# A change to a kernel

A Trainium2 kernel in raw Bass. Each change is traced through the code before it is run; then its result is given, and at the end why.

## The inputs

From the reference program:

~~~python
D_MODEL = 2048
BATCH = 1
SEQ = 256
DEPTH = 1
N_ATTN_HEADS = 8
HEAD_DIM = 128
ATTN_WIDTH = N_ATTN_HEADS * HEAD_DIM
POOL_WIDTH = D_MODEL - ATTN_WIDTH
POOL_WINDOWS = (2, 4, 8, 16)
N_POOL_GROUPS = len(POOL_WINDOWS)
POOL_GROUP_DIM = POOL_WIDTH // N_POOL_GROUPS
MIX_WIDTH = ATTN_WIDTH + POOL_WIDTH
IN_PROJ_WIDTH = 3 * ATTN_WIDTH + POOL_WIDTH
MOBA_BLOCK = 256
MOBA_TOPK = 3
Q_CHUNK = 32
ROT_DIM = HEAD_DIM // 4
ROPE_THETA = 500000.0
D_FF = 5632
EPS = 1e-6
NEG_INF = -1e30
MAX_POS_OFFSET = 1024
kernel_name = "hymba_moba_pool_macaron_layer"
_drawn_inputs = setup_inputs
def setup_inputs(seed: int = 0) -> dict:
    key = jax.random.key(seed)
    ks = jax.random.split(key, 20)
    f32 = jnp.float32
    def normal(k, shape, fan_in):
        return jax.random.normal(k, shape, f32) * (fan_in ** -0.5)
    def gain(k, shape):
        return 1.0 + 0.02 * jax.random.normal(k, shape, f32)
    x = jax.random.normal(ks[0], (BATCH, SEQ, D_MODEL), f32)
    offsets = jax.random.randint(ks[1], (BATCH, 1), 0, MAX_POS_OFFSET, dtype=jnp.int32)
    positions = (jnp.arange(SEQ, dtype=jnp.int32)[None, :] + offsets).astype(jnp.int32)
    return {
        "x": x,
        "positions": positions,
        "norm_ffn1": gain(ks[2], (DEPTH, D_MODEL)),
        "w1_gate": normal(ks[3], (DEPTH, D_MODEL, D_FF), D_MODEL),
        "w1_up": normal(ks[4], (DEPTH, D_MODEL, D_FF), D_MODEL),
        "w1_down": normal(ks[5], (DEPTH, D_FF, D_MODEL), D_FF),
        "norm_mix": gain(ks[6], (DEPTH, D_MODEL)),
        "w_in": normal(ks[7], (DEPTH, D_MODEL, IN_PROJ_WIDTH), D_MODEL),
        "pool_w": normal(ks[8], (DEPTH, N_POOL_GROUPS, POOL_GROUP_DIM, POOL_GROUP_DIM), POOL_GROUP_DIM),
        "pool_scale": 1.0 + 0.1 * jax.random.normal(ks[9], (DEPTH, POOL_WIDTH), f32),
        "w_out": normal(ks[10], (DEPTH, MIX_WIDTH, D_MODEL), MIX_WIDTH),
        "norm_ffn2": gain(ks[11], (DEPTH, D_MODEL)),
        "w2_gate": normal(ks[12], (DEPTH, D_MODEL, D_FF), D_MODEL),
        "w2_up": normal(ks[13], (DEPTH, D_MODEL, D_FF), D_MODEL),
        "w2_down": normal(ks[14], (DEPTH, D_FF, D_MODEL), D_FF),
        "norm_final": gain(ks[15], (D_MODEL,)),
    }
def setup_inputs(seed=0):
    import zlib
    import numpy as np
    out = dict(_drawn_inputs(seed))
    spreads = {}
    factors = {'norm_ffn1': 6.471, 'norm_mix': 5.027, 'norm_ffn2': 8.0, 'norm_final': 2.747}
    for name, (base, spread) in spreads.items():
        noise = np.random.default_rng([zlib.crc32(name.encode()), seed]).standard_normal(out[name].shape)
        drawn = base * np.exp(spread * noise) if base else spread * noise
        out[name] = __import__('jax').numpy.asarray(drawn.astype(out[name].dtype))
    for name, factor in factors.items():
        out[name] = (out[name] * factor).astype(out[name].dtype)
    return out
~~~

## The kernel

This version passes the check below. Parts that the changes do not touch are left out, as marked.

~~~python
from contextlib import ExitStack
import numpy as np
import concourse.bass as bass
from concourse import mybir
F32 = mybir.dt.float32
F32R = mybir.dt.float32r
I32 = mybir.dt.int32
ALU = mybir.AluOpType
ACT = mybir.ActivationFunctionType
AX_X = mybir.AxisListType.X
P = 128
D = 2048
S = 256
# ... lines 14 to 25 left out
FT = FF // P
SB = 4
QCOLS = SB * P
GATE_SBS = FF // QCOLS
# ... lines 30 to 56 left out
GATE_PIECES = (GATE_SBS - FAST_SBS) * 2 * SB_PIECES + FAST_SBS * FAST_PIECES
# ... lines 58 to 79 left out
DOWN_COUNT = tuple(len(pieces) for pieces in DOWN_PIECES)
# ... lines 81 to 147 left out
SQ = 32
# ... lines 149 to 162 left out
def layer_kernel(nc, x, positions, norm_ffn1, w1_gate, w1_up, w1_down, norm_mix, w_in, pool_w,
                 pool_scale, w_out, norm_ffn2, w2_gate, w2_up, w2_down, norm_final,
                 c_ident, c_mask, c_ratio, c_freq, out):
    with ExitStack() as ctx:
# ... lines 167 to 195 left out
        turned = at("turned", [P, 2 * SB, SB, SQ], F32, h_at + (FT - SB) * 2 * S * 4)
        squared = at("squared", [P, SB, 2 * SB, SQ], F32, h_at + (FT - 2) * 2 * S * 4)
        last_turned = at("last_turned", [P, 2 * SB, SB, SQ], F32, act_at)
# ... lines 199 to 204 left out
        last_block = at("last_block", [P, SB, S], F32, h_at + (FT - SB) * 2 * S * 4)
        x_block = at("x_block", [P, SB, S], F32, act_at + 12 * 2 * S * 4)
# ... lines 207 to 212 left out
        mix_lo = at("mix_lo", [P, GROUPS, 2, 2 * P], F32R, h_at + (KT + SB) * 2 * S * 4)
        pooled = at("pooled", [P, 2 * GROUPS, 2 * S], F32R, act_at + SB * 2 * S * 4)
# ... lines 215 to 218 left out
        rope_tmp = at("rope_tmp", [P, 2, SB, ROT], F32, pool_at)
# ... lines 220 to 287 left out
        h_turned = sem("h_turned")
        h_hi_ready = sem("h_hi_ready")
        h_ready = sem("h_ready")
# ... lines 291 to 343 left out
        ffns = [
            dict(gate=w1_gate, up=w1_up, down=w1_down, turn=0, first=0, sb=0, norm=0,
                 added=0, fast=0),
            dict(gate=w2_gate, up=w2_up, down=w2_down, turn=FFN_TURNS + MID_TURNS,
                 first=MID_FIRST + MID_PIECES, sb=GATE_SBS, norm=2, added=4 * ROW_BLOCKS,
# ... lines 349 to 353 left out
        def merges_of(f, i):
            return f["sb"] + i
# ... lines 356 to 370 left out
        def net(f):
            return f["sb"] // GATE_SBS
# ... lines 373 to 396 left out
        def _(sp):
# ... lines 398 to 458 left out
            def load_down(f):
                first = f["first"] + GATE_PIECES
                for c, (nb, kc) in enumerate(DOWN_CHUNKS[net(f)]):
                    if c == 1:
                        sp.wait_ge(lo_ready, first - 1)
                    if c in RESTORE_AT:
                        if c == RESTORE_AT[0]:
                            sp.wait_ge(product_ready, f["sb"] + GATE_SBS)
# ... lines 467 to 488 left out
            for f in ffns:
# ... lines 490 to 497 left out
                if f["turn"] == 0:
                    for c in range(4 * MID_TURNS):
                        sb, kc = c // 4, c % 4
# ... lines 501 to 505 left out
                        else:
                            load_wide(w_out, W0_ORDER[kc], (sb - 8) * QCOLS, MID_FIRST, c)
# ... lines 508 to 517 left out
        def _(pe):
# ... lines 519 to 661 left out
            def fast_gate_up(f, i, shift):
                first, fi = fast_first(f, i), f["sb"] + i
                pe.wait_ge(silu_ready, fi)
                for p, name in enumerate(ORDER):
# ... lines 666 to 668 left out
                    if name == "U6":
                        pe.wait_ge(product_ready, fi)
# ... lines 671 to 701 left out
            def down(f):
                first, sb, count = f["first"] + GATE_PIECES, f["sb"] + GATE_SBS, DOWN_COUNT[net(f)]
                chunks, pieces, begun = DOWN_CHUNKS[net(f)], DOWN_PIECES[net(f)], set()
                pe.wait_ge(silu_ready, sb)
                for p, (c, part) in enumerate(pieces):
                    nb, kc = chunks[c]
                    if nb == 0:
                        pe.wait_ge(h_ready, f["sb"] + kc + 1)
                    if nb == "unit" and kc == 0 and part == "F2":
                        pe.wait_ge(product_ready, sb)
# ... lines 712 to 858 left out
        def _(act_e):
# ... lines 860 to 917 left out
            def round_h(n, k, src):
                act_e.wait_ge(h_turned, EXCHANGED * (n + 1))
                act_e.activation(h[:, bass.ds(k, SB), 0:S].rearrange("p k (m j) -> p k m j", j=SQ),
                                 src[:, :, :, :].rearrange("p m k j -> p k m j"),
                                 ACT.Copy).then_inc(h_hi_ready, 1)
# ... lines 923 to 958 left out
                round_forms(f)
                silu(f["first"], f, True)
            def round_forms(f):
                act_e.wait_ge(raw_forms_ready, 2 * (f["fast"] // FAST_SBS + 1))
                act_e.activation(forms[:, 0, :, :, :], raw_forms[:, :, :, :],
                                 ACT.Copy).then_inc(forms_hi_ready, 1)
            def round_fast(turn, first, nth, p, shift):
                name = ORDER[p]
                act_e.wait_ge(piece_used, first + p - SPLIT_SLOTS + 1)
                if name in SUM_FOR:
                    act_e.wait_ge(summed, len(SUMS) * nth + SUMS.index(SUM_FOR[name]) + 1)
                elif name == "T3":
                    act_e.wait_ge(t3_landed, 16 * (nth + 1))
                else:
                    chunk = CHUNK_OF[name][0]
                    act_e.wait_ge(raw_landed[raw_slot(chunk, shift)],
                                  (turn + (2 if chunk in SECOND else 1)) * 16)
                act_e.activation(fast_split(w_hi, p, shift), fast_raw(name, shift),
                                 ACT.Copy).then_inc(hi_ready, 1)
            def copy_p1(first, fi):
                act_e.wait_ge(piece_used, first + ORDER.index("B1") + 1)
                act_e.wait_ge(product_ready, fi)
                act_e.activation(folds[:, 1, :], banks[:, P1_BANK, :],
                                 ACT.Copy).then_inc(p1_copied, 1)
            def silu_fast(merges):
                act_e.wait_ge(folded, merges + 1)
                for t in range(2):
                    ins = act_e.activation(gu[:, t, :], gu[:, t, :], ACT.Silu,
                                           scale=r_col[:, t:t + 1])
                ins.then_inc(silu_ready, 1)
            def fast_gate_up(f, i, shift):
                turn, first, fi = f["turn"] + 2 * i, fast_first(f, i), f["sb"] + i
                nth = f["fast"] + i - 1
                for p, name in enumerate(ORDER):
                    round_fast(turn, first, nth, p, shift)
                    if name == COPY_P1_AT:
                        copy_p1(first, fi)
                    if name == ROUND_FAST_AT:
                        round_h(fi - 1, SB * i - SB, turned)
                silu_fast(merges_of(f, i))
            def round_down(turn, f, first, p):
                c, part = DOWN_PIECES[net(f)][p]
                act_e.wait_ge(raw_landed[c % RAW_SLOTS], (turn + c // RAW_SLOTS + 1) * 16)
                act_e.wait_ge(piece_used, first + p - SPLIT_SLOTS + 1)
                if part in ("F1", "F3"):
                    act_e.wait_ge(row_summed, 4 * unit_count(f, *DOWN_CHUNKS[net(f)][c])
                                  + (2 if part == "F1" else 4))
                act_e.activation(down_split(w_hi, f, p), down_raw(f, p),
                                 ACT.Copy).then_inc(hi_ready, 1)
            def round_row_forms(f, n):
                act_e.wait_ge(raw_row_forms_ready, len(ROW_FORMS_AT) * net(f) + n + 1)
                act_e.activation(row_forms[:, 0, :, 2 * n:2 * n + 2, :], raw_row_forms[:, :, :, :],
                                 ACT.Copy).then_inc(row_forms_hi_ready, 1)
            def copy_row_p1(f, first, second):
                last = (1 + 3 * UNITS, 24 + 2 * UNITS)[second]
                act_e.wait_ge(piece_used, first + DOWN_PIECES[net(f)].index((last, "F0")) + 1)
                if second:
                    act_e.wait_ge(block_squared, 2 * ROW_BLOCKS * 3 + 4)
                else:
                    act_e.wait_ge(raw_row_forms_ready, len(ROW_FORMS_AT) * (net(f) + 1))
                act_e.activation(gu[:, 0, :], banks[:, P1_BANK, :],
                                 ACT.Copy).then_inc(row_p1_copied, 1)
            def down(f):
                turn, first = f["turn"] + GATE_TURNS, f["first"] + GATE_PIECES
                sb = f["sb"] + GATE_SBS
                for p in range(DOWN_COUNT[net(f)]):
                    round_down(turn, f, first, p)
# ... lines 1026 to 1031 stand in the diff
                    if f["turn"] and p == ROW_P1_AT[1]:
                        copy_row_p1(f, first, 1)
                    if f["turn"] and p == 19:
                        act_e.wait_ge(ones_ready, 1)
                        act_e.activation(col_tmp[:, 1, :], ones[:, 0:2],
                                         ACT.Sqrt).then_inc(sqrt_loaded, 1)
                    if f["turn"] == 0 and p in BLOCK_FEEDS:
                        act_e.wait_ge(gains_ready, 2)
                        feed_block(1, BLOCK_FEEDS.index(p))
                    if p in BLOCK_SQUARES[net(f)]:
                        nb = BLOCK_SQUARES[net(f)].index(p)
                        act_e.wait_ge(block_added, f["added"] + 2 * nb + 2)
                        act_e.wait_ge(row_folded, 8 * (folds_before(f, nb == 2 and net(f)) + 1))
                        square_block(f["norm"] + 1, nb)
            def last_rows(t):
                if t == 0:
                    act_e.wait_ge(block_squared, 2 * ROW_BLOCKS * 4 - 2)
                for n, cols in enumerate(LAST_HALVES):
                    act_e.wait_ge(last_added, 2 * t + n + 1)
                    act_e.activation(gu[:, t, n * S:(n + 1) * S], xr[:, t, cols], ACT.Square,
                                     accum_out=block_sums[:, t, ROW_BLOCKS - 1 + n:ROW_BLOCKS + n])\
                         .then_inc(last_squared, 1)
                act_e.wait_ge(sqrt_loaded, 1)
                act_e.wait_ge(last_squared, 2 * t + 2)
                act_e.wait_ge(sum_begun, 2 + t)
                act_e.activation(col_tmp[:, 0, t:t + 1], block_sums[:, t, ROW_BLOCKS:], ACT.Sqrt,
                                 bias=early_sum[:, t:t + 1]).then_inc(roots_ready, 1)
                act_e.wait_ge(r_ready, 4 + t)
                act_e.wait_ge(block_gained, 2 * ROW_BLOCKS - 2)
                for cols in SCALED_BY_ACT:
                    act_e.activation(out_rows[:, t, cols], out_rows[:, t, cols], ACT.Copy,
                                     scale=r_col[:, t:t + 1]).then_inc(row_scaled_act, 1)
            def middle():
                for p in range(MID_PIECES):
                    round_piece(MID_TURN, MID_FIRST, p)
                    if p == 4:
                        for dst, src in (
                            (pool_w_sb[:, :, :, :], pool_w.rearrange("g (c p) d -> p g c d", p=P)),
                            (mask[:, 0:P], c_mask[:, 0:P]),
                            (mask[:, P:3 * P], c_mask[:, S:2 * S]),
                            (ratio[:, :, :], c_ratio.rearrange("p (g t) -> p g t", g=GROUPS)),
                            (freq[:, :, :], c_freq.rearrange("(o a) r -> o a r", o=1)
                             .broadcast_to((P, 2, ROT))),
                            (pos[:, 0:1], positions[:, 0:P].rearrange("o (p a) -> (o p) a", a=1)),
                            (pos[:, 1:2], positions[:, P:S].rearrange("o (p a) -> (o p) a", a=1)),
                        ):
                            act_e.dma_start(dst, src).then_inc(mixconst_landed, 16)
                    if p == LAST_FEED_AT:
                        feed_block(1, 3, last_block)
                    if p == SQUARE_AT:
                        act_e.wait_ge(block_added, 2 * ROW_BLOCKS)
                        square_block(1, 3)
                    if p == 10:
                        square_roots(1)
                        act_e.wait_ge(trig_step, TRIG_STEPS)
                        act_e.activation(sin[:, :, :], trig[:, 1, :, :], ACT.Sin).then_inc(sines_ready, 1)
                        act_e.activation(cos[:, :, :], trig[:, 2, :, :], ACT.Sin).then_inc(sines_ready, 1)
                    for s in range(4):
                        if p == ROW_ENDS[QK_BLOCKS[s]] + 3:
                            scale_rows(s)
                    if p in (ROW_ENDS[V0] + 3, ROW_ENDS[V1] + 3):
                        vb = 0 if p == ROW_ENDS[V0] + 3 else 1
                        act_e.wait_ge(piece_used, MID_FIRST + ROW_ENDS[V_BLOCKS[vb]])
                        act_e.wait_ge(r_ready, 2)
                        for t in range(2):
                            act_e.activation(v[:, t, vb * QCOLS:(vb + 1) * QCOLS],
                                             banks[:, ROW_BANKS[V_BLOCKS[vb]] + t, :], ACT.Copy,
# ... lines 1099 to 1171 left out
        def _(dve):
            def split_piece(first, p):
# ... lines 1174 to 1176 left out
                dve.tensor_tensor(w_lo[:, s, :], raw[:, (p // 2) % RAW_SLOTS, off:off + PIECE],
                                  w_hi[:, s, :].bitcast(F32), ALU.subtract).then_inc(lo_ready, 1)
            def split_tile(p, k):
                dve.wait_ge((tile_hi_ready, hi_ready)[k], p + 1)
                w, off = slice(k * QCOLS, (k + 1) * QCOLS), p * PIECE + k * QCOLS
                dve.tensor_tensor(w_lo[:, p, w], raw[:, 0, off:off + QCOLS],
                                  w_hi[:, p, w].bitcast(F32),
                                  ALU.subtract).then_inc((tile_lo_ready, lo_ready)[k], 1)
            def feed_pair(norm, k, srcs):
                dve.wait_ge(act_hi_ready, norm * KT + k + 2)
                for j, src in enumerate(srcs):
                    dve.scalar_tensor_tensor(
                        act[:, k + j, S:2 * S], src, gains[:, norm * KT + k + j:norm * KT + k + j + 1],
                        act[:, k + j, 0:S].bitcast(F32), ALU.mult, ALU.subtract).then_inc(act_ready, 1)
# ... lines 1191 to 1193 left out
            def turn_squares(dst, src, first, count):
                for m in range(first, first + count):
                    i, j = m // SB, m % SB
                    rows, cols = slice(j * SQ, (j + 1) * SQ), slice(i * SQ, (i + 1) * SQ)
                    ins = dve.transpose(
                        dst[cols, :, :].rearrange("p k (t q) -> p k t q", t=2)[:, :, :, rows],
                        src[rows, :, :].rearrange("p t (k q) -> p k t q", k=SB)[:, :, :, cols])
# ... lines 1201 to 1229 left out
            def square_h(n):
                dve.wait_ge(product_ready, n + 1)
                dve.transpose(squared[:, :, :, :].rearrange("p c m j -> p m c j"),
                              gu[:, :, :].rearrange("p t (k c i) -> p (t k) c i", c=SB, i=SQ))\
                   .then_inc(h_squared, 1)
            def split_h(n, k, src):
                dve.wait_ge(h_hi_ready, n + 1)
                by_square = "p k (m j) -> p k m j"
                dve.tensor_tensor(h[:, bass.ds(k, SB), S:2 * S].rearrange(by_square, j=SQ),
                                  src[:, :, :, :].rearrange("p m k j -> p k m j"),
                                  h[:, bass.ds(k, SB), 0:S].rearrange(by_square, j=SQ).bitcast(F32),
                                  ALU.subtract).then_inc(h_ready, 1)
# ... lines 1242 to 1295 left out
            def make_forms(f):
# ... lines 1297 to 1312 left out
                for near, far, pairs in ((slice(0, 2), slice(2, 4), slice(0, 2)),
# ... lines 1314 to 1317 left out
                    form_stepped(dve.tensor_tensor(s5, a21, a22, ALU.subtract))
                    form_stepped(dve.tensor_tensor(s2, a11, s5, ALU.subtract))
                    dve.tensor_tensor(s7, a21, a11, ALU.subtract)
                    dve.tensor_tensor(s12, a12, s2, ALU.subtract).then_inc(raw_forms_ready, 1)
            def split_forms(f):
# ... lines 1323 to 1325 left out
                dve.tensor_tensor(forms[:, 1, :, :, :], raw_forms[:, :, :, :],
                                  forms[:, 0, :, :, :].bitcast(F32),
                                  ALU.subtract).then_inc(forms_ready, 1)
# ... lines 1329 to 1361 left out
            def split_fast(first, p, shift):
                dve.wait_ge(hi_ready, first + p + 1)
                dve.tensor_tensor(fast_split(w_lo, p, shift), fast_raw(ORDER[p], shift),
                                  fast_split(w_hi, p, shift).bitcast(F32),
                                  ALU.subtract).then_inc(lo_ready, 1)
            def merge(first, merges):
                dve.wait_ge(piece_used, first)
                dve.wait_ge(folded, merges)
                dve.tensor_tensor(folds[:, :, :], banks[:, UP_BANK:UP_BANK + 2, :], folds[:, :, :],
                                  ALU.add).then_inc(merged, 1)
            def merged_product(n, merges):
                dve.wait_ge(merged, merges)
                dve.wait_ge(silu_ready, n + 1)
                for t in range(2):
                    ins = dve.scalar_tensor_tensor(gu[:, t, :], folds[:, t, :], r_col[:, t:t + 1],
                                                   gu[:, t, :], ALU.mult, ALU.mult)
                ins.then_inc(product_ready, 1)
            def fold_c11(first, nth):
                dve.wait_ge(piece_used, first + ORDER.index("B21") + 1)
                dve.wait_ge(p1_copied, nth + 1)
                dve.tensor_tensor(gu[:, 0, :], banks[:, GATE_BANK, :], folds[:, 1, :],
                                  ALU.add).then_inc(fold_step, 1)
            def fold_v(first, nth):
                dve.wait_ge(piece_used, first + ORDER.index("T2") + 1)
                dve.tensor_tensor(gu[:, 1, :], banks[:, R6_BANK, :], folds[:, 1, :],
                                  ALU.subtract).then_inc(fold_step, 1)
            def fold_v_n5(nth):
                dve.wait_ge(fold_step, 4 * nth + 2)
                dve.tensor_tensor(folds[:, 0, :], banks[:, N5_BANK, :], gu[:, 1, :],
                                  ALU.add).then_inc(fold_step, 1)
            def fold_v_n7(first, nth):
                dve.wait_ge(piece_used, first + ORDER.index("T3") + 1)
                dve.wait_ge(fold_step, 4 * nth + 3)
                dve.tensor_tensor(gu[:, 1, :], banks[:, N7_BANK, :], gu[:, 1, :],
                                  ALU.add).then_inc(fold_step, 1)
            def fold_c21(nth):
                dve.wait_ge(fold_step, 4 * nth + 4)
                dve.tensor_tensor(gu[:, 1, :], banks[:, GATE_BANK + 1, :], gu[:, 1, :], ALU.subtract)
            def fold_v_n5_n7():
                dve.tensor_tensor(folds[:, 1, :], banks[:, N7_BANK, :], folds[:, 0, :],
                                  ALU.add).then_inc(folded, 1)
            def fast_gate_up(f, i, shift):
                turn, first, fi = f["turn"] + 2 * i, fast_first(f, i), f["sb"] + i
                nth = f["fast"] + i - 1
                for p, name in enumerate(ORDER):
                    split_fast(first, p, shift)
                    if name == "G10":
                        merge(first, merges_of(f, i))
                        add_sum("t1_far", first, nth, turn, shift)
                        add_sum("t3_far", first, nth, turn, shift)
                    elif name == "G14":
                        merged_product(fi - 1, merges_of(f, i))
                        square_h(fi - 1)
                    elif name == "F1":
                        add_sum("t2_far", first, nth, turn, shift)
                    elif name == "B0":
                        add_sum("t4_far", first, nth, turn, shift)
                    elif name == "B1":
                        add_sum("t1", first, nth, turn, shift)
                    elif name == "B21":
                        add_sum("t2", first, nth, turn, shift)
                    elif name == "F2":
                        add_sum("t4", first, nth, turn, shift)
                    elif name == "U8":
                        fold_c11(first, nth)
                        fold_v(first, nth)
                    elif name == "T3":
                        fold_v_n5(nth)
                    elif name == "U12":
                        fold_v_n7(first, nth)
                    elif name == "B22":
# ... lines 1433 to 1439 stand in the diff
                                  down_split(w_hi, f, p).bitcast(F32),
                                  ALU.subtract).then_inc(lo_ready, 1)
            row_form_steps = [0]
            def make_row_forms(f, n):
                def stepped(ins):
                    row_form_steps[0] += 1
                    ins.then_inc(row_form_step, 1)
                    dve.wait_ge(row_form_step, row_form_steps[0])
                done = len(ROW_FORMS_AT) * net(f) + n
                tiles = slice(4 * n, 4 * n + 4)
                dve.wait_ge(h_ready, f["sb"] + n + 1)
                dve.wait_ge(row_forms_ready, done)
                if n == 0:
                    dve.wait_ge(h_squared, f["sb"] + GATE_SBS)
                    dve.wait_ge(piece_used, f["first"] + GATE_PIECES)
                whole = gu[:, :, :].rearrange("p a (b n) -> p (a b) n", n=S)
                dve.tensor_tensor(whole, h[:, tiles, 0:S].bitcast(F32),
                                  h[:, tiles, S:2 * S].bitcast(F32),
                                  ALU.add).then_inc(row_whole_ready, 1)
                dve.wait_ge(row_whole_ready, done + 1)
                pairs = gu[:, :, :].rearrange("p i (k t n) -> p i k t n", k=2, t=2)
                a11, a21 = (pairs[:, :, 0, t, :] for t in range(2))
                a12, a22 = (pairs[:, :, 1, t, :] for t in range(2))
                s5, s7, s2, s12 = (raw_row_forms[:, m, :, :] for m in range(4))
                stepped(dve.tensor_tensor(s5, a21, a22, ALU.subtract))
                stepped(dve.tensor_tensor(s2, a11, s5, ALU.subtract))
                stepped(dve.tensor_tensor(s7, a21, a11, ALU.subtract))
                dve.tensor_tensor(s12, a12, s2, ALU.subtract).then_inc(raw_row_forms_ready, 1)
            def split_row_forms(f, n):
                done = len(ROW_FORMS_AT) * net(f) + n
                dve.wait_ge(row_forms_hi_ready, done + 1)
                dve.wait_ge(raw_row_forms_ready, done + 1)
                dve.tensor_tensor(row_forms[:, 1, :, 2 * n:2 * n + 2, :], raw_row_forms[:, :, :, :],
                                  row_forms[:, 0, :, 2 * n:2 * n + 2, :].bitcast(F32),
                                  ALU.subtract).then_inc(row_forms_ready, 1)
            def add_row_sums(f, first, p):
                c, part = DOWN_PIECES[net(f)][p]
                done = 4 * unit_count(f, *DOWN_CHUNKS[net(f)][c])
                w11, w12, w21, w22 = (raw[:, c % RAW_SLOTS, n * QCOLS:(n + 1) * QCOLS]
                                      for n in range(4))
                dve.wait_ge(lo_ready, first + p + 1)
                if part == "F0":
                    dve.tensor_tensor(w11, w11, w12, ALU.add).then_inc(row_summed, 1)
                    dve.wait_ge(row_summed, done + 1)
                    dve.tensor_tensor(w12, w12, w22, ALU.add).then_inc(row_summed, 1)
                else:
                    dve.wait_ge(row_summed, done + 2)
                    dve.tensor_tensor(w11, w11, w22, ALU.add).then_inc(row_summed, 1)
                    dve.wait_ge(row_summed, done + 3)
                    dve.tensor_tensor(w21, w21, w11, ALU.add).then_inc(row_summed, 1)
            def fold_rows(f, n, second):
                done = 8 * folds_before(f, second) + 2 * n
                rows = [[xr[:, t, nb * QCOLS:(nb + 1) * QCOLS]
                         for nb in (2 * second, 2 * second + 1)] for t in range(2)]
                low, high = gu[:, 0, :], gu[:, 1, :]
                def add_half(row, part, weight):
                    return dve.scalar_tensor_tensor(row, part, weight, row, ALU.mult, ALU.add)
                dve.wait_ge(block_added, f["added"] + 4 + 2 * second)
                dve.wait_ge(row_folded, done)
                if n == 0:
                    dve.wait_ge(row_p1_copied, folds_before(f, second) + 1)
                    add_half(rows[0][0], low, 0.5).then_inc(row_folded, 1)
                    dve.wait_ge(row_folded, done + 1)
                    dve.tensor_tensor(low, banks[:, R6_BANK, :], low,
                                      ALU.subtract).then_inc(row_folded, 1)
                elif n == 1:
                    dve.tensor_tensor(high, banks[:, N5_BANK, :], low,
                                      ALU.add).then_inc(row_folded, 1)
                    dve.wait_ge(row_folded, done + 1)
                    dve.tensor_tensor(low, banks[:, N7_BANK, :], low,
                                      ALU.add).then_inc(row_folded, 1)
                elif n == 2:
                    add_half(rows[0][1], high, 0.5).then_inc(row_folded, 1)
                    add_half(rows[1][0], low, -0.5).then_inc(row_folded, 1)
                else:
                    dve.tensor_tensor(high, banks[:, N7_BANK, :], high,
                                      ALU.add).then_inc(row_folded, 1)
                    dve.wait_ge(row_folded, done + 1)
                    add_half(rows[1][1], high, 0.5).then_inc(row_folded, 1)
            def down(f):
                first, sb = f["first"] + GATE_PIECES, f["sb"] + GATE_SBS
                for p, (c, part) in enumerate(DOWN_PIECES[net(f)]):
                    split_down(f, first, p)
                    if p == ADD_AT:
                        merge(first, merges_of(f, GATE_SBS))
                        merged_product(sb - 1, merges_of(f, GATE_SBS))
                    if p == TURN_H_AT:
                        square_h(sb - 1)
                    if part in ("F0", "F1"):
                        add_row_sums(f, first, p)
                    if p in ROW_FORMS_AT:
                        make_row_forms(f, ROW_FORMS_AT.index(p))
# ... lines 1532 to 1537 stand in the diff
                            dve.wait_ge(x_restored, (net(f) + 1) * 16 * len(RESTORE_AT))
                            add_block(nb, DOWN_BANKS[nb], 0.5, first + BLOCK_ENDS[net(f)][nb])
                    for second in range(1 + net(f)):
                        if 0 <= p - FOLD_AT[second] < 4:
                            fold_rows(f, p - FOLD_AT[second], second)
                    if f["turn"] == 0:
                        for b, begin in enumerate(BLOCK_TURNS_AT):
                            if 0 <= p - begin < TURN_STEPS:
                                dve.wait_ge(row_folded, 8)
                                if b:
                                    dve.wait_ge(act_ready, KT + 4 * b)
                                turn_block(b, 2 * b + 2, p - begin, TURN_STEPS)
                        if p in BLOCK_FEEDS:
                            feed_block(1, BLOCK_FEEDS.index(p))
                    else:
                        if p in BLOCK_GAINS:
                            dve.wait_ge(row_folded, 8 * 3)
                            dve.wait_ge(piece_used, first + SECOND_LAST)
                            gain_block(BLOCK_GAINS.index(p))
                        if p == EARLY_MEAN_AT:
                            begin_sum()
            def begin_sum():
                dve.wait_ge(block_squared, 2 * ROW_BLOCKS * 3 + 2 * ROW_BLOCKS - 2)
                dve.tensor_reduce(col_tmp[:, 1, :], block_sums[:, :, 0:ROW_BLOCKS - 1], AX_X,
                                  ALU.add).then_inc(sums_added, 1)
                dve.wait_ge(sums_added, 4)
                dve.tensor_scalar(early_sum[:, :], col_tmp[:, 1, :], D * EPS, None,
                                  ALU.add).then_inc(sum_begun, 1)
            def gain_block(nb):
                dve.wait_ge(out_gain_landed, 16)
                dve.wait_ge(block_added, ffns[1]["added"] + 2 * nb + 2)
                cols = slice(nb * QCOLS, (nb + 1) * QCOLS)
                for t in range(2):
                    dve.scalar_tensor_tensor(out_rows[:, t, cols], xr[:, t, cols], 2 * ROOT_D,
                                             out_gain[:, cols], ALU.mult,
                                             ALU.mult).then_inc(block_gained, 1)
                if nb == 0:
                    last = out_gain[:, SCALED_BY_DVE[2]]
                    dve.tensor_scalar(last, last, 2 * ROOT_D, None,
                                      ALU.mult).then_inc(last_gain_scaled, 1)
            def last_rows(t):
                nb = ROW_BLOCKS - 1
                dve.wait_ge(tail_half, t + 1)
                for n, cols in enumerate(LAST_HALVES):
                    dve.scalar_tensor_tensor(
                        xr[:, t, cols], banks[:, DOWN_BANKS[nb] + t, n * S:(n + 1) * S], 0.5,
                        xr[:, t, cols], ALU.mult, ALU.add).then_inc(last_added, 1)
                early, whole = early_sum[:, t:t + 1], whole_sum[:, t:t + 1]
                y, tmp, r = col_tmp[:, 0, t:t + 1], col_tmp[:, 1, t:t + 1], r_col[:, t:t + 1]
                dve.wait_ge(last_squared, 2 * t + 1)
                dve.wait_ge(sum_begun, 1 + t)
                dve.tensor_tensor(early, early, block_sums[:, t, nb:nb + 1],
                                  ALU.add).then_inc(sum_begun, 1)
                dve.wait_ge(last_squared, 2 * t + 2)
                dve.wait_ge(sum_begun, 2 + t)
                dve.tensor_tensor(whole, block_sums[:, t, nb + 1:nb + 2], early,
                                  ALU.add).then_inc(whole_ready, 1)
                dve.wait_ge(whole_ready, 1 + t)
                dve.wait_ge(roots_ready, 4 + t)
                step(dve.reciprocal(tmp, y))
                step(dve.scalar_tensor_tensor(tmp, whole, tmp, y, ALU.mult, ALU.add))
                dve.reciprocal(r, tmp).then_inc(r_ready, 1)
                dve.wait_ge(r_ready, 4 + t)
                dve.wait_ge(last_added, 2 * t + 2)
                dve.wait_ge(block_gained, 2 * ROW_BLOCKS - 2)
                dve.wait_ge(last_gain_scaled, 1)
                early_cols, next_cols, last = SCALED_BY_DVE
# ... lines 1605 to 1609 left out
            def angles():
# ... lines 1611 to 1622 left out
                step(dve.tensor_scalar(turns, turns, ROUND_MAGIC, None, ALU.subtract))
# ... lines 1624 to 1630 left out
            def rotate(s):
# ... lines 1632 to 1634 left out
                rot = gu[:, :, :].rearrange("p t (k q) -> p t k q", k=SB)[:, :, :, 0:ROT]
                half = ROT // 2
                by_head = lambda table, a, b: table[:, :, a:b].unsqueeze(2).to_broadcast(
                    [P, 2, SB, b - a])
# ... lines 1639 to 1646 left out
            def turn_qk(s, step):
# ... lines 1648 to 1650 left out
                ins = turn_squares(qk[:, k:k + SB, :], gu, first, min(3, 16 - first))
# ... lines 1652 to 1654 left out
            def near_window(g):
# ... lines 1656 to 1673 left out
                dve.scalar_tensor_tensor(own, cur, 1.0 / WINDOWS[g], own, ALU.mult,
                                         ALU.subtract).then_inc(pooled_lo_groups, 1)
            def middle():
                for p in range(MID_PIECES):
# ... lines 1678 to 1744 left out
                    if (p - VALUES_AT - 5) % HEAD_STEP == 0 and 0 <= hd < HEADS:
                        dve.wait_ge(attn_hi_ready, hd + 1)
                        dve.tensor_tensor(h[:, hd, S:2 * S], banks[:, 3, 0:S],
                                          h[:, hd, 0:S].bitcast(F32),
                                          ALU.subtract).then_inc(attn_ready, 1)
                    if p in MIX_WEIGHTS_AT:
# ... lines 1751 to 1753 left out
                        dve.tensor_tensor(mix_lo[:, gs, :, :], pool_w_sb[:, gs, :, :],
                                          mix_hi[:, gs, :, :].bitcast(F32),
                                          ALU.subtract).then_inc(mix_lo_ready, 1)
                    if p in POOLED_AT:
                        for j, g in enumerate(POOLED_AT[p]):
                            dve.wait_ge(pooled_hi_ready, (1 if g >= 2 else 3) + j)
                            dve.tensor_tensor(pooled[:, 2 * g:2 * g + 2, S:2 * S],
                                              u[:, 2 * g:2 * g + 2, :],
                                              pooled[:, 2 * g:2 * g + 2, 0:S].bitcast(F32),
                                              ALU.subtract).then_inc(pooled_lo_ready, 1)
                    if p == MIXED_AT:
                        for j, g in enumerate(MIX_GROUPS):
                            for db in range(2):
                                k = 2 * g + db
                                dve.wait_ge(pool_mix_hi, 2 * j + db + 1)
                                dve.scalar_tensor_tensor(
                                    h[:, HEADS + k, S:2 * S], mixed_sums(g, db),
                                    gains[:, 3 * KT + k:3 * KT + k + 1],
                                    h[:, HEADS + k, 0:S].bitcast(F32), ALU.mult,
                                    ALU.subtract).then_inc(pool_mix_ready, 1)
                    if p >= W0 + 8:
                        nb = (p - W0) // 8
                        if p % 8 == ADD_AT:
                            add_block(nb - 1, W_BANKS[nb - 1], 1.0, MID_FIRST + W0 + 8 * nb)
                        if 0 <= p % 8 - ADD_AT < 4:
                            turn_block(nb - 1, W_ADDED + 2 * nb, p % 8 - ADD_AT, 4)
                        if p % 8 == SQUARE_AT:
                            feed_block(2, nb - 1)
            dve.memset(ones[:, :], 1.0).then_inc(ones_ready, 1)
            dve.wait_ge(gains_turned, 1)
            dve.tensor_copy(gains[:, 0:KT], banks[:, 7, 0:KT]).then_inc(gains_ready, 1)
            for f in ffns:
                if f["turn"] == 0:
                    first_gate_up()
                else:
                    gate_up_by_block(f)
                with dve.Fori(0, FAST_SBS // 2) as m:
                    fast_gate_up(f, 2 * m + 1, 0)
                    fast_gate_up(f, 2 * m + 2, 2)
                down(f)
                if f["turn"] == 0:
                    middle()
            for t in range(2):
                last_rows(t)
        @block.gpsimd
        def _(pool):
            def far_windows():
                n = [0]
                def step(ins):
                    n[0] += 1
                    ins.then_inc(pool_step, 1)
                    pool.wait_ge(pool_step, n[0])
                for g in (3, 2):
                    pool.wait_ge(u_ready, U_GROUPS.index(g) + 1)
                    own = u[:, 2 * g:2 * g + 2, :]
                    cur = own
                    for j in range(g + 1):
                        d = 2 ** j
                        nxt = window[:, j % 2, :, :]
                        pool.tensor_copy(nxt[:, :, 0:d], cur[:, :, 0:d])
                        step(pool.tensor_tensor(nxt[:, :, d:S], cur[:, :, d:S], cur[:, :, 0:S - d],
                                                ALU.add))
                        cur = nxt
                    step(pool.tensor_tensor(cur[:, :, 0:16], cur[:, :, 0:16],
                                            ratio[:, g, :].unsqueeze(1).to_broadcast([P, 2, 16]),
                                            ALU.mult))
                    step(pool.tensor_scalar(cur, cur, 1.0 / WINDOWS[g], None, ALU.mult))
                    pool.tensor_tensor(own, cur, own, ALU.subtract).then_inc(pooled_hi_groups, 1)
            def exchange(n, dst):
                pool.wait_ge(h_squared, n + 1)
                for q in range(SB):
                    for c in range(SB):
                        for_half = dst[c * SQ:(c + 1) * SQ, :, :, :].rearrange(
# ... lines 1827 to 1838 stand in the diff
                    pool.dma_start(raw[:, slot, 0:PIECE].rearrange("p (t n) -> p t n", n=QCOLS),
# ... lines 1840 to 1845 stand in the diff
                    far_windows()
TRIG_STEPS = 11
QK_TILES = (0, HEADS, SB, HEADS + SB)
_INS = ["x", "positions", "norm_ffn1", "w1_gate", "w1_up", "w1_down", "norm_mix", "w_in", "pool_w",
        "pool_scale", "w_out", "norm_ffn2", "w2_gate", "w2_up", "w2_down", "norm_final"]
_DROP_LEAD = {"x", "w1_gate", "w1_up", "w1_down", "w_in", "pool_w", "w_out", "w2_gate", "w2_up",
              "w2_down"}
def shape_constants():
    q = np.arange(P)[:, None]
    k = np.arange(S)[None, :]
    mask = np.concatenate([np.where(k <= q + t * P, 0.0, MASKED) for t in range(2)], axis=1)
    t = np.arange(16)
    ratio = np.concatenate([w / np.minimum(t + 1, w) for w in WINDOWS])
    freq = THETA ** (-np.arange(0, ROT, 2, dtype=np.float64) / ROT)
    sign = np.where(np.arange(ROT) < ROT // 2, -1.0, 1.0)
    f = np.float32
    return {
        "c_ident": np.eye(P, dtype=f),
        "c_mask": mask.astype(f),
        "c_ratio": np.broadcast_to(ratio.astype(f), (P, 16 * GROUPS)).copy(),
        "c_freq": np.stack([np.concatenate([freq, freq]), sign]).astype(f),
    }
def build(nc, args):
    layer_kernel(nc, **args)
def kernel(**inputs):
    import concourse.bacc as _bacc
    from concourse import mybir as _mybir
    from concourse.bass_utils import run_bass_kernel_spmd as _run
    nc = _bacc.Bacc("TRN2", target_bir_lowering=False, num_devices=1)
    arrays, args = {}, {}
    named = {n: np.ascontiguousarray(inputs[n]) for n in _INS}
    named.update(shape_constants())
    for name, a in named.items():
        arrays[f"in_{name}"] = a
        ap = nc.dram_tensor(f"in_{name}", a.shape, _mybir.dt.from_np(a.dtype),
                            kind="ExternalInput").ap()
        args[name] = ap[0] if name in _DROP_LEAD else ap
    o = nc.dram_tensor("out_0", (1, S, D), _mybir.dt.float32, kind="ExternalOutput").ap()
    args["out"] = o[0]
    build(nc, args)
    r = _run(nc, [arrays], core_ids=[0])
    return r.results[0]["out_0"]
~~~

## The check

Each version is built for the chip and then run in the instruction-level simulator with its race detector on. The run must end, and the outputs must be finite and agree with the reference within bounds. A version can fail by a data race, a semaphore race, a deadlock, NaN or inf, wrong values, a read of memory that it has not written, or a refusal by the build. The simulator fills memory that was never written with NaN and refuses most reads of bytes that still belong to an earlier tile.

## Change 1, to the kernel above

~~~diff
--- before.py
+++ after.py
@@ -1026,6 +1026,7 @@
                     if p - 2 in ROW_FORMS_AT:
                         round_row_forms(f, ROW_FORMS_AT.index(p - 2))
                     if p == ROW_LAST_H_AT:
+                        act_e.wait_ge(h_ready, sb - 1)
                         round_h(sb - 1, FT - SB, last_turned)
                     if p == ROW_P1_AT[0]:
                         copy_row_p1(f, first, 0)
@@ -1433,7 +1434,6 @@
                         fold_c21(nth)
                     elif name == "U14":
                         fold_v_n5_n7()
-                        split_h(fi - 1, SB * i - SB, turned)
             def split_down(f, first, p):
                 dve.wait_ge(hi_ready, first + p + 1)
                 dve.tensor_tensor(down_split(w_lo, f, p), down_raw(f, p),
@@ -1532,6 +1532,7 @@
                     if p - 3 in ROW_FORMS_AT:
                         split_row_forms(f, ROW_FORMS_AT.index(p - 3))
                     if p == ROW_LAST_H_AT + 1:
+                        dve.wait_ge(h_ready, sb - 1)
                         split_h(sb - 1, FT - SB, last_turned)
                     for nb, at_piece in BLOCK_ADDS[net(f)].items():
                         if p == at_piece:
@@ -1827,12 +1828,21 @@
                             "p (t q) k j -> p t q (k j)", q=SB)[:, :, q, :]
                         pool.dma_start(for_half, squared[q * SQ:(q + 1) * SQ, c, :, :]
                                      .rearrange("p (t k) j -> p t (k j)", k=SB)).then_inc(h_turned, 16)
+            def split_h(n, k):
+                pool.wait_ge(h_hi_ready, n + 1)
+                pool.wait_ge(h_ready, n)
+                by_square = "p k (m j) -> p k m j"
+                pool.tensor_tensor(h[:, k:k + SB, S:2 * S].rearrange(by_square, j=SQ),
+                                   turned[:, :, :, :].rearrange("p m k j -> p k m j"),
+                                   h[:, k:k + SB, 0:S].rearrange(by_square, j=SQ).bitcast(F32),
+                                   ALU.subtract).then_inc(h_ready, 1)
             for f in ffns:
                 if f["turn"]:
                     pool.wait_ge(block_added, f["added"])
                     pool.dma_start(x_saved.rearrange("(t p) n -> p t n", p=P),
                                    xr[:, :, :]).then_inc(x_stored, 16)
                 for i in range(1, GATE_SBS):
+                    pool.wait_ge(h_ready, f["sb"] + i - 1)
                     exchange(f["sb"] + i - 1, turned)
                     slot = raw_slot("u0", 0 if i % 2 else 2)
                     pool.wait_ge(summed, len(SUMS) * (f["fast"] + i - 1) + SUMS.index("t1") + 1)
@@ -1840,6 +1850,7 @@
                                    f["up"][2 * P:4 * P, i * QCOLS:(i + 1) * QCOLS]
                                    .rearrange("(t p) n -> p t n", p=P),
                                    accum_op=ALU.add).then_inc(t3_landed, 16)
+                    split_h(f["sb"] + i - 1, SB * (i - 1))
                 exchange(f["sb"] + GATE_SBS - 1, last_turned)
                 if f["turn"] == 0:
                     pool.wait_ge(qk_ready, 4)
~~~

### Trace

1. The diff, in order.
 - ACT `down`: a wait `h_ready >= sb - 1` before the last `round_h`.
 - DVE `fast_gate_up`: `split_h(fi - 1, ...)` on `turned` removed at U14.
 - DVE `down`: a wait `h_ready >= sb - 1` before the last `split_h`.
 - Pool: a new `split_h(n, k)` that reads `turned` and the high half of `h`, writes the low half and increments `h_ready`.
 - Pool loop: a wait on `h_ready` before each `exchange`, and a call of `split_h` after the accumulating DMA.

2. Counts. D_FF is 5632 and QCOLS is 512, so GATE_SBS = 11 and FT = 44. The pool loop runs i = 1 to 10. In net 0 (f["sb"] = 0), n = 0 to 9 and k = 0, 4, ..., 36. In net 1 (f["sb"] = 11), n = 11 to 20 and k is the same. The removed DVE call had n = fi - 1 and k = SB*i - SB, so each n and k has exactly one replacement. n = 10 and n = 21 stay on DVE with k = 40.

3. Values of `h_ready`. At i = 1 the pool waits for 0, then `split_h(0, 0)` waits for `h_hi_ready >= 1` and `h_ready >= 0`, and makes 1. At i = 5, it waits for 4 and makes 5. At i = 10, it waits for 9 and makes 10. DVE then waits `h_ready >= sb - 1` = 10 and makes 11. Net 1 begins with the pool wait for 11, makes 12, and reaches 21. DVE waits for 21 and makes 22. Can increments of two engines meet one wait in either order? Every increment stands behind a wait for the one before it, so the series is a single chain; PE's `f["sb"] + kc + 1` and DVE's `f["sb"] + n + 1` each name a definite increment.

4. Does the pool subtraction see landed data? `turned` is written by the `exchange` DMAs, and the pool does not wait on `h_turned` itself. ACT does: `act_e.wait_ge(h_turned, EXCHANGED * (n + 1))` precedes the activation that increments `h_hi_ready`. The pool wait for n + 1 therefore follows both the full DMA count and the high half. The Trainium skill's DMA page says the full count means the data landed. Both inputs are covered.

5. Can the next exchange overwrite `turned` while the pool still reads it? The skill's GPSIMD page warns that consecutive Pool instructions are no barrier between the cores, so program order is not enough. For i = 2 the code has `pool.wait_ge(h_ready, 1)` before `exchange(1, turned)`, and that increment is attached to the subtraction. For i = 10 the wait is for 9. In net 1, i = 1, the wait for 11 includes all earlier reads. The ACT read of `turned` is before `h_hi_ready`, hence earlier still.

6. The last exchange has no new wait, but its destination is `last_turned`, at `act_at`, while `turned` is at tile FT - SB = 40 of `h`. The subtraction with k = 36 touches tiles 36 to 39. `exchange(10, last_turned)` reads `squared` at tile 42. No byte is shared with the pending subtraction.

7. The last `round_h` writes high halves of tiles 40 to 43. `turned` is 8*4*32*4 = 4096 bytes, hence tiles 40 and 41, so this write lands on bytes that `split_h(9)` on the pool reads. The added ACT wait for 10 orders it, and 21 does so in net 1. The DVE low-half write into the same tiles has the same added wait. Both overwriters are held.

8. The removed DVE block took `wait_ge(h_hi_ready, n + 1)` with it. Did that protect `squared`? `square_h(n + 1)` overwrites tiles 42 and 43, which `exchange(n)` reads by DMA. The printed `square_h` waits only for `product_ready`. However, ACT runs `round_h(fi - 1, ...)` inside its piece loop and passes its `h_turned` wait before it issues any later `round_fast`. DVE reaches G14 of the next superblock only after `split_fast` waits for `hi_ready` of that superblock's pieces, which ACT produced after the wait. The DMA reads are finished by then. For n + 1 = 10, DVE's `split_down` waits for `hi_ready` of down pieces, later again. The protection persists through another chain.

9. Does `gu` lose a guard? `square_h` reads `gu`; later `fold_c11` and `fold_v` overwrite it on the same DVE queue. The removed call stood after those folds, at U14, so it never stood between them. `silu_fast` waits for `folded`, incremented by `fold_v_n5_n7`, which also preceded the removed call. No guard for `gu` came from it.

10. Readers of the low halves. PE `down` waits for `h_ready >= f["sb"] + kc + 1`; for kc = 3 this is 4, from the pool in net 0. `make_row_forms` waits likewise, for n = 2 the value 3. Both name the new writer through the semaphore. As for old contents at net 1, the pool's write to tiles 0 to 3 is behind ACT's high write to the same tiles and behind `h_squared` 12 from DVE, so it follows what those engines had already passed. The earlier code put the DVE write behind the same `h_hi_ready`. Some readers of the middle phase are left out.

11. Is there a cycle? In trip i the pool needs `h_squared` (DVE at G14), `summed` for t1 (DVE at B1), then `h_hi_ready` (ACT at ROUND_FAST_AT). ACT needs `t3_landed` for T3, whose DMA is issued before the pool blocks in `split_h`. ACT's `round_h` needs `h_turned` from the exchange issued earlier in the same trip. The DVE sums do not wait for `h_ready`. Of the splits, the next `exchange` needs the current one only. At the end ACT waits for 10, the pool needs `h_hi_ready` 10, which ACT gave during the last fast superblock, before `down`. After `exchange(10)` the DVE wait for 10 is already satisfied. `load_down` does not depend on the pool split in the printed lines. No cycle appears.

12. Operand legality. All three operands are in SBUF with P partitions and free shape [4, 8, 32]; `turned` is [P, 8, 4, 32] rearranged to p k m j. No PSUM is touched. Subtraction by `pool.tensor_tensor` already stands in `far_windows`. The output view of `h` keeps the dtype that DVE wrote, and the high half is bitcast to F32, as PE's split scheme needs. The skill's page gives the ordinary elementwise GPSIMD path as fp32 computation. It does not say how a float32r output is treated there; a small uncertainty stays. Contention with DVE for the shared port costs time, not values.

13. Weighing. No fault has been found in order, counts or shape. The riskiest new access is the pool's read of `turned` against the following exchange and the final `round_h`; `pool.wait_ge(h_ready, f["sb"] + i - 1)` and `act_e.wait_ge(h_ready, sb - 1)` close it. The forecast is that the version passes, with residual doubt on the left-out lines and the rounded output on this engine.

Verdict before the run: it passes the check (chance of passing: 83 in 100).

### Result

The version passed the check. It also gave the right result on a Trainium2 chip.

## Why change 1 passed

A near version failed with a data race:

~~~text
RaceCondition: Single-core race (core 0)
WRITE(h_51) without proper synchronization with prior op READ(turned_65) which is Pool instruction #185, but this WRITE is only synchronized with Pool instructions through #167.
Prior Instruction I-10901 :  PL TensorTensor wait:S[h_ready]>=9 out=[dt.float32r@h_51_set+18688:[[22528, 128], [512, 4], [1, 256]]] in=[dt.float32@turned_65_set:[[1024, 128], [32, 4], [128, 8], [1, 32]], dt.float32@h_51_set+18432:[[22528, 128], [512, 4], [1, 256]]] op=AluOpType.subtract  update:S[h_ready]++1
[cut]
~~~

From that version to this one:

~~~diff
--- before.py
+++ after.py
@@ -1027,4 +1027,5 @@
                         round_row_forms(f, ROW_FORMS_AT.index(p - 2))
                     if p == ROW_LAST_H_AT:
+                        act_e.wait_ge(h_ready, sb - 1)
                         round_h(sb - 1, FT - SB, last_turned)
                     if p == ROW_P1_AT[0]:
~~~

The risk is a new reader of `turned`. Its 4096 bytes lie on tiles 40 and 41 of `h`, and the last `round_h(sb - 1, FT - SB, last_turned)` on ACT writes high halves of tiles 40 to 43. ACT's own wait there is on `h_turned`, which counts exchange DMAs. The pool issues `exchange(10)` after `split_h(9, 36)` without waiting for the subtraction to finish, so that count does not show the read is over. The added `act_e.wait_ge(h_ready, sb - 1)` does: 10 in net 0 and 21 in net 1 are the increments attached to the last pool subtraction.

The near version lacks only this line. Its message names I-10901, the pool subtraction with `wait:S[h_ready]>=9`, output offset 18688 = 36*512 + 256, and a read of `turned_65`, hence n = 9, k = 36. The unnamed WRITE(h_51) is likely ACT's last `round_h`. DVE's wait for 10 already stood there, but it guards only the low-half write.

The deciding rule comes from the code's overlap and the message: a write on another engine must be ordered after the read it destroys, by something that shows that read complete, such as its own increment or a chain of waits that includes it. Earlier exchanges into `turned` are held by `pool.wait_ge(h_ready, f["sb"] + i - 1)`.

The trace in hindsight. The forecast was right. Step 7 decided it: it found the overlap of `turned` with tiles 40 and 41 and named the ACT wait that the near version lacks. Step 11 has one false sentence: "After `exchange(10)` the DVE wait for 10 is already satisfied". No pool wait for the subtraction stands between `split_h(9, 36)` and those DMAs of `exchange(10, last_turned)`, so they can be issued while the subtraction is unfinished; 10 arrives when it completes. No cycle follows, so the conclusion stands. The simulator pass settles for the checker the left-out lines on which steps 10 and 11 leaned. The correct chip result settles for that run step 12's doubt about the output, which the message prints as `dt.float32r`.

To carry over. When a subtraction or other read is moved to another engine, list every later writer of the bytes its inputs overlap, aliases under another name included, and check that each is ordered, directly or through a chain of waits, after the moved instruction's completion and not only after DMAs issued after it.
